# A change to a kernel

A Trainium2 kernel in raw Bass. Each change is traced through the code before it is run; then its result is given, and at the end why.

## The inputs

From the reference program:

~~~python
D_MODEL = 1024
BATCH = 1
SEQ = 512
DEPTH = 2
N_MEM = 256
N_MIXERS = 2
N_A = (DEPTH + 1) // 2
N_B = DEPTH // 2
MIX_WIDTH = D_MODEL
MEM_HEADS = 4
MEM_HEAD_DIM = MIX_WIDTH // 4 // MEM_HEADS
MEM_WIDTH = MEM_HEADS * MEM_HEAD_DIM
MIXER_WIDTH = MIX_WIDTH - MEM_WIDTH
GLA_HEADS = 4
GLA_DV = MIXER_WIDTH // GLA_HEADS
GLA_DK = GLA_DV // 2
GLA_HK = GLA_HEADS * GLA_DK
GLA_GATE_RANK = 16
GLA_GATE_TAU = 16.0
GLA_CHUNK = 64
GLA_IN = 2 * GLA_HK + MIXER_WIDTH + GLA_GATE_RANK + MEM_WIDTH + MIX_WIDTH
DIL_GROUPS = ((128, 1), (512, 4), (2048, 16))
DIL_HEADS = 6
DIL_HEAD_DIM = MIXER_WIDTH // DIL_HEADS
DIL_IN = len(DIL_GROUPS) * 3 * MIXER_WIDTH + MEM_WIDTH + MIX_WIDTH
ROPE_THETA = 500000.0
ROPE_DIM = DIL_HEAD_DIM // 4
NORM_EPS = 1e-6
CTX_LEN = 256
GRID_W = 64
HG_WIDTH = D_MODEL // 2
HG_DIM = 128
HG_HEADS = HG_WIDTH // HG_DIM
CHUNK = 64
DA_WIDTH = D_MODEL // 4
DA_HEADS = 4
DA_V = DA_WIDTH // DA_HEADS
DA_QK = DA_V // 2
Q_BLOCK = 128
FT_GROUPS = 4
def setup_inputs(seed=0):
    out = dict(first_inputs(seed))
    for name, value in second_inputs(seed + 1).items():
        if name != "x":
            out[name + "_2"] = value
    return out
def setup_inputs(seed=0):
    import zlib
    import numpy as np
    out = dict(_drawn_inputs(seed))
    spreads = {}
    factors = {'mem_norm_w': 8.0,
     'norm_w': 2.813,
     'b_gate': 2.694,
     'gla_norm_w': 5.505,
     'norm_g_2': 3.02,
     'hg_lb_logits_2': 8.0,
     'hg_onorm_2': 8.0,
     'da_subln_2': 8.0}
    for name, (base, spread) in spreads.items():
        noise = np.random.default_rng([zlib.crc32(name.encode()), seed]).standard_normal(out[name].shape)
        drawn = base * np.exp(spread * noise) if base else spread * noise
        out[name] = __import__('jax').numpy.asarray(drawn.astype(out[name].dtype))
    for name, factor in factors.items():
        out[name] = (out[name] * factor).astype(out[name].dtype)
    return out
~~~

## The kernel

This version passes the check below. Parts that the changes do not touch are left out, as marked.

~~~python
import math
import itertools
from collections import Counter
from contextlib import ExitStack
import numpy as np
import concourse.bass as bass
from concourse import mybir
F32 = mybir.dt.float32
F32R = mybir.dt.float32r
BF16 = mybir.dt.bfloat16
U16 = mybir.dt.uint16
U32 = mybir.dt.uint32
# ... lines 13 to 40 left out
        lo, hi = CW[name]
# ... lines 42 to 97 left out
        self.steps, self.count = [], Counter()
    def add(self, kind, *key):
        self.count[kind] += 1
        self.steps.append((kind, self.count[kind], key))
        return self.count[kind]
class Ring:
    def __init__(self, *aps):
        self.aps, self.until, self.busy, self.i = list(aps), [() for _ in aps], [False] * len(aps), 0
# ... lines 106 to 116 left out
        self.until[j], self.busy[j] = points, False
# ... lines 118 to 120 left out
    def wait_ge(self, name, value):
        if self.met.get(name, 0) < value:
            self.met[name] = value
            self.o.wait_ge(self.sems(name), value)
    def wait_all(self, points):
        for name, value in points:
            self.wait_ge(name, value)
# ... lines 128 to 131 left out
    def activation(self, out, in_, func, **kw):
        need = ACT_SET.get(func)
        if need is not None and need != self.loaded:
            self.o.preload_act_table_set(need)
            self.loaded = need
        return self.o.activation(out, in_, func, **kw)
# ... lines 138 to 151 left out
    for _ in range(start):
        next(follow, None)
    due = 0
    for _ in lead:
# ... lines 156 to 159 left out
    for _ in follow:
# ... lines 161 to 163 left out
    for _ in lead:
# ... lines 165 to 171 left out
        self.slot, self.view, self.ready, self.until, self.loads = slot, view, ready, until, loads
class Proj:
    def __init__(self, out, pairs, need, until, copies, free, beside=None):
        self.beside = beside
        self.out, self.pairs, self.need, self.until, self.copies, self.free = out, pairs, need, until, copies, free
# ... lines 177 to 181 left out
        self.banks, self.until, self.hn = (0, 1, 2, 3), (), None
# ... lines 183 to 185 left out
        self.pair, self.turn, self.out, self.need, self.vneed = pair, turn, out, [], []
        self.state, self.q_ready, self.steps, self.lv, self.am, self.slots = {}, {}, [], {}, {}, {}
        self.cum, self.kt, self.dec, self.begun, self.multiplied, self.ended, self.gneed = {}, {}, {}, False, False, False, None
def build(nc, A, out, dump=None):
    with ExitStack() as ctx:
        made = {}
        def sem(name):
            if name not in made:
                made[name] = ctx.enter_context(nc.semaphore("s_" + name))
            return made[name]
        PS = ctx.enter_context(nc.psum_tensor("PS", [128, 8, 512], F32))[:, :, :]
        top = [-(-nc.sbuf_base // 32) * 32]
        def at(name, offset, cols, dt=F32):
# ... lines 199 to 204 left out
        BMOD = sb("BMOD", 96)
        MOD = sb("MOD", 2 * 96)
# ... lines 207 to 210 left out
        XC = sb("XC", 2048)
# ... lines 212 to 214 left out
        WR = sb("WR", 2 * 4096)
# ... lines 216 to 218 left out
        AR_AT = top[0]
        ARN = (nc.sbuf_usable_end - AR_AT) // 4
        AR = at("AR", AR_AT, ARN)
        XSP = nc.dram_tensor("x_spill", (128, 6144), F32, kind="Internal").ap()
        class Arena:
            def __init__(self, base=AR, size=ARN, at=0):
                self.at, self.base, self.size = at, base, size
            def get(self, cols):
                assert self.at + cols <= self.size, (self.at, cols, self.size)
                self.at += cols
                return self.base[:, self.at - cols:self.at]
# ... lines 230 to 232 left out
        ident, ones, eps = con("ident"), con("ones"), con("eps")[:, 0:1]
# ... lines 234 to 257 left out
        bank = lambda b: PS[:, b, :]
# ... lines 259 to 262 left out
        P = Plan()
        wslots = {i: WR[:, 4096 * i:4096 * (i + 1)] for i in range(2)}
        wslots.update({f"q{i}": WR[:, 1024 * i:4096] for i in range(4)})
        wuntil, wloads, wturn = {i: () for i in wslots}, Counter(), [0]
# ... lines 267 to 273 left out
        def fence():
            return P.add("fence")
        def load(src, kt, n, slot=None):
            if slot is None:
                slot = wturn[0] % 2
# ... lines 279 to 286 left out
        def load_flat(ap, cols):
            slot = wturn[0] % 2
# ... lines 289 to 293 left out
        def proj(out_, pairs, chunk, need, until, copies, free=(), beside=None, hold=False):
# ... lines 295 to 304 left out
        def count_copies(p):
            for eng, *_ in p.copies:
                count = copies_a if eng == "a" else copies_d
# ... lines 308 to 318 left out
        def tok(act_k, i, chunk, c0, n, ring, need, dst, eng, scale=None, free=(), K=8):
# ... lines 320 to 324 left out
        def feat(act_k, lo, hi, chunk, c0, m, ring, need, dst, eng, scale=None, free=(), K=8):
# ... lines 326 to 357 left out
        P.add("setup")
        ar = Arena()
        KV = ar.get(2 * 1024)
        first_base = ar.at
# ... lines 362 to 370 left out
        def mem_job(m, PB, PT, sring, tring, oring):
# ... lines 372 to 379 left out
            n = P.add("ma_x", m)
# ... lines 381 to 386 left out
            n = P.add("ma_t", m)
            tring.done(j, ("ma_c", n))
            PB.done(jp, ("ma_t", n))
# ... lines 390 to 396 left out
            n = P.add("ma_f", m)
            oring.done(j, ("ma_f", n))
# ... lines 399 to 402 left out
        def project_out(BRv, nb, tiles, gain, extra, W, copies, finish, need=None, r=None, between=None, free=()):
            def turned(i):
                points = []
                for a in range(0, nb, 4):
# ... lines 407 to 413 left out
                    t.n = P.add("turn", t)
                    turn_counts[t.eng] += 1
                    t.done = ("turn_" + t.eng, turn_counts[t.eng])
# ... lines 417 to 420 left out
            got = turned(tiles[0])
            for i in tiles:
                points, got = got, turned(i + 1) if i + 1 in tiles else None
                ps, bs = [], []
                for c, w in enumerate(W):
                    b = 4 + (2 * i + c) % 4
                    steps = proj(bank(b), [(src(k)[:, 128 * i:128 * i + 128], w.view[:, k, :]) for k in range(8)], w, points,
                                 out_until.get(b, ()), copies(i, c, bank(b)), free)
# ... lines 429 to 436 left out
        turn_counts, out_until = Counter(), {}
        def add_x(i, c, bk):
            o = X3[:, i, 512 * c:512 * c + 512]
            return [("d", o, bk, "add")]
        def out_weights(wout):
            return [load(wout[:, 512 * c:512 * c + 512], 8, 512) for c in range(2)]
# ... lines 443 to 451 stand in the diff
                c = len(chunks)
                if c < count:
# ... lines 454 to 490 stand in the diff
        P.add("ld", "gcon", WGU[0:16, :], A["w_gate_up"].rearrange("o a n -> (o a) n"), 0, ())
        P.add("ld", "gcon", R64, A["k_gla"][:, 0:512].bitcast(F32), 0, ())
        P.add("ld", "gcon", CAUSAL, A["k_gla"][:, 512:576], 0, ())
        wa = A["w_in_a"][0]
        split_slot()
        kvs = [[(A["w_memkv"][l][:, lo:lo + 256], 256) for lo in (0, 256)] for l in range(2)]
# ... lines 497 to 500 left out
        def fetch():
            if len(fetched) < len(some):
                ap, n = some[len(fetched)]
                fetched.append(load(ap, 8, n, ("q0", "q2")[len(fetched) % 2]))
# ... lines 505 to 510 left out
        mods = modulation(0, MODH, 7, [1] * 12)
# ... lines 512 to 521 left out
        def steps_of(out_, pairs, w, need, dst, eng, scale=None, free=(), halves=True):
            j, bk, until = fring.take()
            o = out_(bk)
            for p in proj(o, pairs, w, need, until, [(eng, dst, o, scale)], free):
                if halves:
# ... lines 527 to 529 left out
            if not halves:
# ... lines 531 to 534 left out
        def memkv(l, need, between=lambda: None):
            n = len(got)
            w = piece()
            for f in range(2):
                yield from steps_of(lambda bk: bk[:, 0:256], [(w.view[:, k, 128 * f:128 * f + 128], hk(k)[:, 512:768]) for k in range(8)], w, need,
                                    kT[l][:, f, :], eng_of(f), halves=False)
                between()
            w = piece()
            for i in range(2):
                yield from steps_of(lambda bk: bk[:, 0:256], [(hk(k)[:, 512 + 128 * i:640 + 128 * i], w.view[:, k, :]) for k in range(8)], w, need,
                                    vM[l][:, i, :], eng_of(i), halves=False)
# ... lines 546 to 552 left out
        def features(w, c0, m, dst, eng, scale=None):
            yield from steps_of(lambda bk: bk[0:m, 0:512], [(w.view[:, k, c0:c0 + m], hk(k)[:, 0:512]) for k in range(8)], w, ths[5], dst, eng, scale)
        def tokens(dst, eng, free=()):
            w = piece()
            for i in range(4):
                yield from steps_of(lambda bk: bk[:, 0:256], [(hk(k)[:, 128 * i:128 * i + 128], w.view[:, k, :]) for k in range(8)], w, ths[5],
                                    dst(i), eng(i), None, free, halves=False)
        def projections():
            yield from memkv(0, ths[1], next_norm)
            next_norm()
            P.add("setup2")
            yield from features(piece(), 0, 16, GL[0:16, :], "d")
            ready = got[-1:]
            for h in range(4):
                j, bk, until = fring.take()
                n = P.add("gl", h, bk[0:96, :], until, ready)
# ... lines 569 to 650 left out
        for _ in with_some(with_some(projections(), lanes, LANES), mods, 1.4, 5):
            pass
        for _ in with_some(lanes, mods, 1):
            pass
        for _ in mods:
# ... lines 656 to 663 left out
        ar = Arena(at=first_base)
# ... lines 665 to 669 left out
        for _ in range(2):
# ... lines 671 to 694 left out
        def parts_load(p, until=()):
            if p < len(SEQ):
                n = sum(w for _, w, _ in SEQ[p])
                slot = p % 2 if p else "first"
# ... lines 699 to 721 left out
        def three(w, of, c0, n, lo, hi, features=False):
# ... lines 723 to 744 left out
        def rec_bufs(K, V, nt, nd, mask, early, late, products, weights, decays):
            TT = 128 * nt
            def own(get):
                return dict(SP=[Ring(get(nt * V)) for _ in range(nd)], QH=[Ring(get(TT)) for _ in range(nd)], DEC=[Ring(decays.pop()) for _ in range(nd)])
            both = dict(KH=Ring(early(TT)), KT=[Ring(early(K * nt)) for _ in range(nd)], mask_need=mask)
# ... lines 750 to 754 left out
        def prepare(H, before=None):
# ... lines 756 to 910 left out
        for slot in range(2):
# ... lines 912 to 917 left out
        oring.until[0] = out_until[7]
# ... lines 919 to 942 left out
        def gate_job(ring):
            for at_ in range(19, 22):
                w, c0 = parts[at_], 384 * (at_ - 19)
# ... lines 946 to 1060 left out
        for _ in itertools.chain(mems, gates):
# ... lines 1062 to 1143 left out
        for l in range(2):
            both = l == 0
# ... lines 1146 to 1148 left out
            ar = Arena()
# ... lines 1150 to 1221 left out
            for b_ in range(2):
                def get(n, b_=b_):
                    if b_:
                        return X[:, 768 * n:768 * n + 768] if n < 5 else XC[:, 768 * (n - 5):768 * (n - 4)]
                    return EX[:, 768 * n:768 * n + 768] if n < 5 else ar.get(768)
# ... lines 1227 to 1231 left out
            set_until = [(), (("spill", spilled[0]),), ()]
            early, beside = Arena(at=early_at), Arena(at=ar.at, size=early_at)
# ... lines 1234 to 1253 left out
            def project(h, prr=prr, slots=None, after=None, both=both, l=l, sets=sets, heads=heads, th=th, set_until=set_until):
# ... lines 1255 to 1285 left out
                def one(n, lo, hi, last, o, got):
# ... lines 1287 to 1297 left out
                    if slots and last:
                        weights(n + 2)
                late_copies = slots is not None
# ... lines 1301 to 1311 left out
                ng = P.count["hg"]
                if slots is None:
                    w = load([(128 * j, 128, a) for j, a in enumerate(pieces(h)[3:])], 8, 256)
                    ws += [Chunk(w.slot, w.view[:, :, 128 * j:128 * j + 128], w.ready, w.until, ()) for j in range(2)]
                yield
                for i in range(6):
# ... lines 1318 to 1320 left out
                    if i == 4:
                        for d in range(2):
                            P.add("hl", LG[d], ng - 1 + d)
                        H.need += [("hl", P.count["hl"]), ("hg_k", ng), ("hq", nq)] + ([] if both else [("qzero", P.count["qzero"])])
# ... lines 1325 to 1332 left out
                    if i < nt and slots is None:
                        p = proj_now(bk[:, 0:256], [(hk(k)[:, 128 * i:128 * i + 128], w.view[:, k, :]) for k in range(8)], v, th, until, [cv, cg], free,
                                     hold=late_copies)
                    elif i < nt:
                        p = proj_now(bk[:, 0:128], x(v) + x(g), v, [g.ready, *th], until, [cv, cg], free, bk[:, 128:256], hold=late_copies)
                        wuntil[g.slot] = wuntil[v.slot]
# ... lines 1339 to 1343 left out
                if h == 2:
                    early_w[h + 1] = load(pieces(h + 1)[0], 8, 128, slots(h + 1)[0])
# ... lines 1346 to 1348 left out
                H.gneed = ("hv", P.count["hv"])
            def main(h, heads=heads, set_until=set_until):
                def ended():
                    heads[h].ended = True
                    set_until[h % 3] = (("hoe", P.count["hoe"]), ("ho", P.count["ho"]), ("hl_p", heads[h].weighed), ("hl_q", heads[h].weighed))
                yield from recur(heads[h], ended)
            by_quarter = lambda h: [quarters[(5 * h + j) % 2] for j in range(5)]
            def third_set(set_until=set_until):
                split_slot()
                set_until[2] = wuntil[1]
# ... lines 1359 to 1366 left out
            attention_stage(l, [4, 5, 0, 1, 2, 3] if both else [0, 1, 2, 3], QKT, DV, BR, PAs, PTds, SQ, fill)
            for _ in filling:
                pass
            fence()
            for d in range(2):
                P.add("ld", "mask", hb[0]["mask"][d].bitcast(U16), A["k_mask"][:, 512 * d:512 * d + 512], P.count["fence"], ())
            levels_first(heads[0])
            preps = [prepare(heads[h + 1], heads[h]) for h in range(3)] + [iter(())]
            early_w[2] = load(pieces(2)[0], 8, 128, by_quarter(2)[0])
            flow = itertools.chain(*[project(h, prr=hturn, slots=by_quarter, after=heads[0] if h == 3 else None) for h in (2, 3)])
            spare = ["q0"]
            def freed(heads=heads, spare=spare):
# ... lines 1379 to 1392 stand in the diff
            P.add("ld", "spill", X, XSP[:, 0:4096], n, (("spill", spilled[0]),))
            spilled[0] += 16
            if both:
                P.add("ld", "spill", XC, XSP[:, 4096:6144], n, ())
                spilled[0] += 16
            xneed = [("spill", spilled[0])]
            TT = 128 * nt
            LO_AT, WC_AT, AC_AT = AR_AT + 4 * 6144, AR_AT + 4 * 12288, AR_AT + 4 * 18432
            HH = [at(f"HI{l}", HT_AT, 6144, F32R).rearrange("p (k n) -> p k n", k=8)[:, :, 0:TT], k3(at(f"LO{l}", LO_AT, 8 * TT, F32R), 8)]
            WC = at(f"WC{l}", WC_AT, 3 * 2048, F32R)
            AC = at(f"AC{l}", AC_AT, 8 * TT, F32R)
            assert 18432 + 8 * TT <= ARN
            Yf = AR[:, 0:nt * 1024].rearrange("p (i n) -> p i n", i=nt)
            SQs, TMs, DGs = ([AR[:, 18432 + 1024 * j + 512 * c:18944 + 1024 * j + 512 * c] for c in range(2)] for j in range(3))
            hn = [HNB, AR[:, 21504:22528]]
            tmps = [AR[:, 22528 + 512 * c:23040 + 512 * c] for c in range(2)]
# ... lines 1409 to 1418 left out
            def after_y(i, ps, bs, GV=GV, rows=rows, xneed=xneed, SQs=SQs, TMs=TMs, items=items, hn=hn, tmps=tmps, HH=HH, cols=cols, cneed=cneed, l=l):
                next(rows, None)
                gneed = [("rr_a", rr_counts["a"]), ("rr_d", rr_counts["d"])]
                n = P.add("rs", [bank(b) for b in bs], [p.n for p in ps], SQs, TMs, xt(i), GV[:, 0 if i < 4 else 1, :], [*gneed, *xneed])
# ... lines 1423 to 1439 left out
            fspans = [(0, 512), (512, 768)] if both else [(0, 512)]
# ... lines 1441 to 1446 left out
            def convert(kind, b, c):
# ... lines 1448 to 1453 left out
                if c == (3 if kind == "up" else 1):
                    wuntil[w.slot] = (("cv_d", n),)
# ... lines 1456 to 1464 left out
            drn = banks(6, 7) if both else banks(4, 5, 6, 7)
            ufree = {b_: [*tr.until[b_], *(("norm_m", 2 * items[-1].n),)] if b_ < 2 else [("norm_m", 2 * items[-1].n)] if b_ < 4 else list(out_until[b_]) for b_ in range(6)}
            for b_, j in zip((6, 7) if both else (4, 5, 6, 7), range(4)):
# ... lines 1468 to 1508 left out
            for kind, b, c in sched:
# ... lines 1510 to 1531 left out
                elif c == 0:
                    for _ in gating:
                        pass
                    halves = [conv.pop((kind, b, c_)) for c_ in range(2)]
# ... lines 1536 to 1538 left out
                    def ending(halves=halves, b=b, ja=ja, ac=ac, an=an, done={}, nu=tuple(x for b_ in (2, 3) for x in ufree[b_]), both=both, nt=nt, down=down,
                               Yf=Yf, GF=GF, fneed=fneed, yat=yat, JUNK=JUNK, hn1=hn1, cols=cols, cneed=cneed, ths=ths):
                        for i in range(nt + 3):
                            if i < nt:
                                for c_, (j, o, ready) in enumerate(halves):
                                    down(i, c_, b, o, ready, ac, an)
                            if 1 <= i <= nt:
                                done[i - 1] = add_normed(Yf[:, i - 1, :], i - 1, GF, [*fneed, ("dn_d", yat[i - 1, 0]), ("dn_d", yat[i - 1, 1])], JUNK)
                                if not both:
                                    P.add("store", i - 1, done[i - 1])
                            if both and 2 <= i <= nt + 1:
# ... lines 1550 to 1553 left out
                            if both and i >= 3:
# ... lines 1555 to 1559 left out
                    if not both:
                        for _ in follow:
                            pass
                    if both:
# ... lines 1564 to 1567 left out
        def pe_program(e):
            mm = lambda o, l, r, start, stop: e.o.matmul(o, l, r, start=start, stop=stop, skip_group_check=True)
            def turn(bk, ins):
                for i, a in enumerate(ins):
                    m = e.o.transpose(bk[0:a.shape[1], 128 * i:128 * i + a.shape[0]], a, ident[0:a.shape[0], 0:a.shape[0]])
                return m
# ... lines 1574 to 1577 left out
            def setup(n):
                e.wait_ge("const", CONST_N)
                turn(bank(0), [VR[0:VTOT, :], BR_[0:96, :], GR[0:4, 0:96], GR[0:5, 128:256]]).then_inc(sem("set_pe"))
            def fence(n):
                e.o.drain().then_inc(sem("fence"))
                e.wait_ge("fence", 4 * n)
            def norm2(n, v):
                for hf in range(2):
# ... lines 1586 to 1590 left out
                    turn(bank(v.banks[(u - 1) % len(v.banks)]), [hn[:, 128 * (4 * hf + k):128 * (4 * hf + k + 1)] for k in range(4)]).then_inc(sem("norm_t"))
            def pj0(n, p):
                e.wait_all(p.need)
                e.wait_all(p.until)
                half = len(p.pairs) // 2
                for k in range(half):
                    mm(p.out, *p.pairs[k], k == 0, False)
            def pj1(n, p):
                half = len(p.pairs) // 2
                out, first = (p.out, 0) if p.beside is None else (p.beside, half)
                for k in range(half, len(p.pairs)):
# ... lines 1602 to 1607 left out
            def ma_t(n, m):
                e.wait_ge("ma_e", n)
                e.wait_all(m.tb_until)
                turn(m.tb, [m.p[:, 128 * j:128 * j + 128] for j in range(2)]).then_inc(sem("ma_t"))
            def ma_o(n, m):
                e.wait_ge("ma_c", n)
                e.wait_all(m.ob_until)
                group(m.ob[:, 0:64], [(m.t[:, 128 * j:128 * j + 128], m.v[j]) for j in range(2)]).then_inc(sem("ma_o"))
            def turn_(n, t):
# ... lines 1617 to 1636 stand in the diff
                e.wait_ge("gcon", 48)
                mm(bk, WGU[0:16, 96 * h:96 * h + 96], GL[0:16, :], True, True).then_inc(sem("gl_p"))
            def hp3(n, H, d, a, b, kh, kt, bk, until, kt_until, ready):
                e.wait_ge(*ready)
                e.wait_all(until)
                turn(bk, [kh[0:H.K, 128 * i:128 * i + 128] for i in range(a, b)]).then_inc(sem("hp_t"))
            def hp4(n, H, some, bk, until):
# ... lines 1644 to 1667 left out
            def ho(n, H, i, bk, until):
# ... lines 1669 to 1676 left out
                for t in range(2):
                    for d in range(len(H.dirs)):
                        if i + t in H.state[d]["at"]:
                            e.wait_ge(*H.state[d]["at"][i + t])
# ... lines 1681 to 1687 left out
            def g3(n, g, bk, until):
                e.wait_ge("g_o", n)
                e.wait_all(until)
                turn(bk, [g.lg[:, 128 * i:128 * i + 128] for i in range(4)]).then_inc(sem("g_t"))
# ... lines 1692 to 1700 left out
            def g5(n, g, to, until, u):
                e.wait_ge(*g.turned)
# ... lines 1703 to 1708 left out
            def g6(n, g, i, bk, until):
                o = lambda t, lo: bk[lo:lo + 64, 192 * t:192 * t + 192]
                e.wait_ge(*g.masked)
                e.wait_ge(*g.at[3 if i == 0 else 6])
# ... lines 1713 to 1722 left out
            def qturn(n, ins, tb, until, ready, to, eng, free):
                e.wait_ge(*ready)
                e.wait_all(until)
                turn(tb, ins).then_inc(sem("qturn_p"))
# ... lines 1727 to 1732 left out
            def da_t(n, a, x, lo, hi, tb, until, eng):
                e.wait_ge("da_e", x)
                e.wait_all(until)
                turn(tb, [a.p[:, 128 * j:128 * j + 128] for j in range(lo, hi)]).then_inc(sem("da_t"))
# ... lines 1737 to 1744 left out
            def df_s(n, a):
                e.wait_ge("df_e", 2 * (n - 1))
                for lo, hi in a.spans:
                    b = 0 if lo == a.spans[0][0] else 1
                    for m_ in range(2):
                        m = e.o.matmul(bank(2 * m_ + b)[:, 0:hi - lo], a.q[m_], a.k[m_][:, lo:hi], start=True, stop=True)
                m.then_inc(sem("df_s"))
            def df_t(n, a):
# ... lines 1753 to 1755 left out
                for lo in range(0, a.nk, 4):
                    m = turn(bank(4 + lo // 4), [a.p[:, 128 * j:128 * j + 128] for j in range(lo, min(a.nk, lo + 4))])
                m.then_inc(sem("df_t"))
            def df_o(n, a):
                e.wait_ge("df_c", n)
                group(bank(5)[:, 256:320], [(a.t[:, 128 * j:128 * j + 128], a.v[j]) for j in range(a.nk)]).then_inc(sem("df_o"))
# ... lines 1762 to 1783 left out
            return dict(setup=setup, fence=fence, norm2=norm2, pj0=pj0, pj1=pj1, ma_s=ma_s, ma_t=ma_t, ma_o=ma_o, turn=turn_, mod_m=mod_m, mod_t=mod_t,
                        gl=gl, hp3=hp3, hp4=hp4, hl3=hl3, ho=ho, g3=g3, g4=g4, g5=g5, g6=g6, qturn=qturn, da_s=da_s, da_t=da_t, da_o=da_o, rr=rr, df_s=df_s,
                        df_t=df_t, df_o=df_o, up=up, dn=dn, dump=dumped(e))
        def act_program(e):
            def rstd(st, n, count, name, v):
                e.wait_ge(name, v)
                e.activation(st[:, n:2 * n], st[:, 0:n], ACT.Ln, scale=1.0 / count, bias=eps).then_inc(sem(name))
                e.wait_ge(name, v + 1)
                e.activation(st[:, n:2 * n], st[:, n:2 * n], ACT.Exp, scale=-0.5).then_inc(sem(name))
            def setup(n):
                e.wait_ge("const", CONST_N)
            def setup2(n):
# ... lines 1796 to 1804 left out
            def fence(n):
                e.o.drain().then_inc(sem("fence"))
                e.wait_ge("fence", 4 * n)
            def norm1(n, v):
# ... lines 1809 to 1814 left out
            def norm2(n, v):
                if v.split:
                    for hf in range(2):
# ... lines 1818 to 1823 left out
                        e.activation(hi, k3(v.tmps[hf]), ACT.Copy).then_inc(sem("norm_h"))
            def pj1(n, p):
                if not p.hold:
                    pjc(n, p)
            def pjc(n, p):
                for eng, to, bk, scale in p.copies:
                    if eng == "a":
                        e.wait_ge("pj", p.n)
                        e.wait_all(p.free)
                        e.activation(to, bk, ACT.Copy, scale=1.0 if scale is None else scale).then_inc(sem("pj_a"))
            def ma_x(n, m):
                st = stat(4, 8, n)
# ... lines 1836 to 1841 stand in the diff
                if t.eng == "a":
                    e.wait_ge("turn_p", n)
                    for j, (to, bk, scale) in enumerate(t.copies):
                        c = e.activation(to, bk, ACT.Copy, scale=1.0 if scale is None else scale)
                    c.then_inc(sem("turn_a"))
            def gl(n, h, bk, until, ready):
                z, m = LGA[0:96, h, :], TMP[0:96, :]
# ... lines 1849 to 1855 left out
            def hp1(n, H, d, kh, kh_until, dec, dec_until, qh, qh_until):
# ... lines 1857 to 1866 left out
            def hp3(n, H, d, a, b, kh, kt, bk, until, kt_until, ready):
                K = H.K
# ... lines 1869 to 1872 left out
                e.activation(o, i3, ACT.Copy).then_inc(sem("hp_v"))
# ... lines 1874 to 1892 left out
            def g3(n, g, bk, until):
                e.wait_ge("g_t", n)
                o = g.KT.rearrange("p (i n) -> p i n", i=4)
                e.activation(o, bk.rearrange("p (i n) -> p i n", i=4)[:, :, 0:96], ACT.Copy).then_inc(sem("g_v"))
# ... lines 1897 to 1904 left out
            def qturn(n, ins, tb, until, ready, to, eng, free):
                if eng == "a":
# ... lines 1907 to 1909 left out
                    e.activation(to, tb[:, 0:128 * w].rearrange("p (g n) -> p g n", g=w), ACT.Copy).then_inc(sem("qturn_a"))
# ... lines 1911 to 1915 left out
            def da_t(n, a, x, lo, hi, tb, until, eng):
                if eng == "a":
                    e.wait_ge("da_t", n)
                    e.wait_all(a.t_until)
                    e.activation(a.t[:, 128 * lo:128 * hi], tb[:, 0:128 * (hi - lo)], ACT.Copy).then_inc(sem("da_ca"))
# ... lines 1921 to 1925 left out
            def rr(n, gv, dg, g, bk, until, eng):
                if eng == "a":
                    e.wait_ge("rr_p", n)
                    e.activation(gv, bk, ACT.Copy).then_inc(sem("rr_a"))
# ... lines 1930 to 1950 left out
            def df_t(n, a):
                e.wait_ge("df_t", n)
                e.wait_ge("df_o", n - 2)
                for lo in range(0, a.nk, 4):
                    hi = min(a.nk, lo + 4)
                    m = e.activation(a.t[:, 128 * lo:128 * hi], bank(4 + lo // 4)[:, 0:128 * (hi - lo)], ACT.Copy)
# ... lines 1957 to 1973 left out
            def cvh(n, hi, src, ready, until):
                e.wait_ge(*ready)
                e.wait_all(until)
                e.activation(hi, src, ACT.Copy).then_inc(sem("cv_a"))
            def gt(n, v, pg, pu, up_n, until, late, a_until):
                e.wait_ge("up", up_n)
                e.wait_all(until)
                e.activation(v, pg, ACT.Silu).then_inc(sem("gt_s"))
                if late:
                    gt_end(n, late, a_until)
            def gt_end(n, late, a_until):
                hi, lo, v, m, _ = late
# ... lines 1986 to 1992 stand in the diff
            tt, ts, stt, copy = e.o.tensor_tensor, e.o.tensor_scalar, e.o.scalar_tensor_tensor, e.o.tensor_copy
            def setup(n):
                e.wait_ge("set_pe", 1)
                bk = bank(0)
                copy(VEC[:, 0:VTOT], bk[:, 0:VTOT]).then_inc(sem("set_d"))
                copy(BMOD, bk[:, 128:224]).then_inc(sem("set_d"))
                copy(MISC[0:96, 0:4], bk[0:96, 256:260]).then_inc(sem("set_d"))
                copy(MISC[:, 4:9], bk[:, 384:389]).then_inc(sem("set_d"))
                e.wait_ge("set_d", 4)
            def setup2(n):
                for l in range(2):
                    ts(MISC[:, 7 + l:8 + l], MISC[:, 7 + l:8 + l], 1.0 - LIN[l], None, ALU.mult).then_inc(sem("set_d"))
                e.wait_ge("more", 16 * len(MORE_LOADS))
# ... lines 2006 to 2037 left out
            def fence(n):
                e.o.drain().then_inc(sem("fence"))
                e.wait_ge("fence", 4 * n)
            def norm1(n, v):
# ... lines 2042 to 2044 left out
            def norm2(n, v):
                for hf in range(2):
# ... lines 2047 to 2049 left out
                    gb = v.g[:, ks].unsqueeze(2).broadcast_to([128, 4, 128])
# ... lines 2051 to 2054 left out
                    tt(to, k3(bank(v.banks[(u - 1) % len(v.banks)])), gb, ALU.mult).then_inc(sem("norm_m"))
                    if v.b is not None:
                        bb = v.b[:, ks].unsqueeze(2).broadcast_to([128, 4, 128])
                        e.wait_ge("norm_m", u)
                        tt(to, to, bb, ALU.add).then_inc(sem("norm_b"))
# ... lines 2060 to 2065 left out
            def pj1(n, p):
                if not p.hold:
                    pjc(n, p)
            def pjc(n, p):
                for eng, to, bk, scale in p.copies:
                    if eng == "d":
# ... lines 2072 to 2075 left out
                        elif scale is None:
                            c = copy(to, bk)
# ... lines 2078 to 2080 left out
            def ma_x(n, m):
                st = stat(4, 8, n)
                e.wait_ge("ma_s", n)
                e.wait_ge("ma_f", n - 8)
# ... lines 2085 to 2087 left out
            def ma_t(n, m):
# ... lines 2089 to 2091 left out
                e.wait_ge("ma_t", n)
                e.wait_all(m.t_until)
                copy(m.t[:, 0:256], m.tb[:, 0:256]).then_inc(sem("ma_c"))
            def ma_f(n, m):
# ... lines 2096 to 2098 left out
                ts(m.o, m.ob[:, 0:64], st[:, 3:4], None, ALU.mult).then_inc(sem("ma_f"))
            def ga(n, b, g):
                e.wait_ge("ga_a", n)
                tt(b, b, g, ALU.mult).then_inc(sem("ga_d"))
            def turn_(n, t):
                if t.eng == "d":
                    e.wait_ge("turn_p", n)
# ... lines 2106 to 2130 stand in the diff
                ts(z, bk, NBG[:, h:h + 1], None, ALU.add).then_inc(sem("gl_z"))
                e.wait_ge("gl_a", 3 * n)
                ts(z, z, 0.0, 1.0 / 16.0, ALU.min, ALU.mult).then_inc(sem("gl_m"))
                e.wait_ge("gl_m", n)
                stt(z, m, -1.0 / 16.0, z, ALU.mult, ALU.add).then_inc(sem("gl_l"))
            def hp1(n, H, d, kh, kh_until, dec, dec_until, qh, qh_until):
                k, lg, rev, order = H.dirs[d]
# ... lines 2138 to 2145 left out
                tt(kh.rearrange("p (i n) -> p i n", n=128), end.broadcast_to([K, nt, 128]), b3, ALU.subtract).then_inc(sem("hp_s"))
# ... lines 2147 to 2149 left out
            def hp5(n, H, a, d, r, g):
# ... lines 2151 to 2153 left out
                if a == 0:
                    e.wait_all(H.state[d]["until"])
                    copy(s3[:, nx, :], r).then_inc(sem("hp_u"))
                else:
                    e.wait_ge(*H.state[d]["at"][i])
                    e.wait_ge("hp_d", DEC_N[id(H), d])
                    stt(s3[:, nx, :], s3[:, i, :], H.dec[d][0:H.K, i:i + 1], r, ALU.mult, ALU.add).then_inc(sem("hp_u"))
            def hl1(n, H, i, d, xb, until):
                k, lg, rev, order = H.dirs[d]
                K = H.K
# ... lines 2164 to 2167 left out
                for l in range(7):
                    h = 64 >> l
                    v = lambda a: a.rearrange("p (n t h) -> p n t h", t=2, h=h)
                    b4 = v(lg[:, lo:hi])
                    ref = b4[:, :, 1, 0:1] if rev else b4[:, :, 0, h - 1:h]
                    s = tt(v(x3[:, l, :])[:, :, 0 if rev else 1, :], b4[:, :, 0 if rev else 1, :], ref.broadcast_to([K, 128 // h, h]), ALU.subtract)
# ... lines 2174 to 2182 left out
            def hl4(n, H, d, L, M, m_until, Am, a_until):
                rev = H.dirs[d][2]
                mk = H.b["mask"][rev].bitcast(BF16).unsqueeze(1).broadcast_to([128, 2, 512])
# ... lines 2186 to 2188 left out
                tt(M.rearrange("p (t n) -> p t n", t=2), L["S"], mk, ALU.mult).then_inc(sem("hl_z"))
# ... lines 2190 to 2204 left out
            def g1(n, g):
                e.wait_ge("gcon", 48)
                e.wait_all(g.lneed)
                e.o.tensor_tensor_scan(g.lg, R64[0:96, :], g.lg, 0.0, ALU.mult, ALU.add).then_inc(sem("g_c"))
            def g2(n, g):
# ... lines 2210 to 2214 left out
                tt(c8(g.lg), c8(g.k), c8(g.E)[:, :, 63:64].broadcast_to([96, 8, 64]), ALU.mult).then_inc(sem("g_o"))
            def g4(n, g, bk, until):
# ... lines 2217 to 2219 left out
                e.o.copy_predicated(g.A, CAUSAL.unsqueeze(1).broadcast_to([128, 4, 64]), bk[:, 0:256].rearrange("p (i n) -> p i n", i=4)).then_inc(sem("g_a"))
            def g5(n, g, to, until, u):
                e.wait_ge("g_p", n)
                c0 = min(to)
                if c0:
                    e.wait_ge(*g.at[c0 - 1])
                for c, r in to.items():
                    if c == 0:
                        copy(g.SP[:, 1, :], r).then_inc(sem("g_u"))
                    else:
                        e.wait_ge("g_u", u + c - c0)
# ... lines 2231 to 2256 left out
            def qturn(n, ins, tb, until, ready, to, eng, free):
                if eng == "d":
# ... lines 2259 to 2261 left out
                    copy(to, tb[:, 0:128 * w].rearrange("p (g n) -> p g n", g=w)).then_inc(sem("qturn_d"))
            def da_x(n, a):
# ... lines 2264 to 2268 left out
                for gg in range(3):
                    c0, wd = 128 * offs[gg], 128 * a.ns[gg]
                    stt(a.p[:, c0:c0 + wd], sall[:, gg, 0:wd], 128.0 ** -0.5, DM[:, ends[gg] - wd:ends[gg]], ALU.mult, ALU.add).then_inc(sem("da_k"))
# ... lines 2272 to 2276 left out
            def da_t(n, a, x, lo, hi, tb, until, eng):
# ... lines 2278 to 2281 left out
                if eng == "d":
                    e.wait_ge("da_t", n)
                    e.wait_all(a.t_until)
                    copy(a.t[:, 128 * lo:128 * hi], tb[:, 0:128 * (hi - lo)]).then_inc(sem("da_cd"))
# ... lines 2286 to 2296 left out
            def rg(n, cl, dg, c):
                e.wait_ge("rr_c", c)
                e.wait_ge("rr_p", n - 2)
                tt(k3(dg), ident.unsqueeze(1).broadcast_to([128, 4, 128]), cl.unsqueeze(2).broadcast_to([128, 4, 128]), ALU.mult).then_inc(sem("rr_g"))
            def rr(n, gv, dg, g, bk, until, eng):
                if eng == "d":
                    e.wait_ge("rr_p", n)
                    copy(gv, bk).then_inc(sem("rr_d"))
# ... lines 2305 to 2341 left out
            def df_o(n, a):
                e.wait_ge("df_o", n)
                copy(a.o, bank(5)[:, 256:320]).then_inc(sem("df_y"))
# ... lines 2345 to 2350 left out
            def df_f(n, a):
                e.wait_ge("df_q", 4 * n)
                v = a.rows.rearrange("p (h n) -> p h n", h=4)
                tt(v, v, stat(44, 8, n)[:, 4:8].unsqueeze(2).broadcast_to([128, 4, 64]), ALU.mult)
# ... lines 2355 to 2373 left out
                hi, lo, v, m, _ = late
                e.wait_ge("gt_h", m)
                tt(lo, v, hi.bitcast(F32), ALU.subtract).then_inc(sem("gt_l"))
            def dn(n, o, ac, tk, bk, need, y, first, before):
                e.wait_ge("dn", n)
                if first:
                    copy(y, bk).then_inc(sem("dn_d"))
# ... lines 2381 to 2387 stand in the diff
        def pool_program(e):
            tt = e.o.tensor_tensor
            def fence(n):
                e.o.drain().then_inc(sem("fence"))
                e.wait_ge("fence", 4 * n)
            def hp2(n, H, d, kh, qh):
                e.wait_ge("hp_x", n)
                tt(qh, H.q, qh, ALU.mult).then_inc(sem("hp_p"))
            def hl1(n, H, i, d, xb, until):
                k, lg, rev, order = H.dirs[d]
                K = H.K
# ... lines 2399 to 2402 left out
                for l in range(7):
                    h = 64 >> l
                    v = lambda a: a.rearrange("p (n t h) -> p n t h", t=2, h=h)
                    b4 = v(lg[:, lo:hi])
                    ref = b4[:, :, 1, 0:1] if rev else b4[:, :, 0, h - 1:h]
                    s = tt(v(x3[:, l, :])[:, :, 1 if rev else 0, :], ref.broadcast_to([K, 128 // h, h]), b4[:, :, 1 if rev else 0, :], ALU.subtract)
# ... lines 2409 to 2424 left out
            return dict(fence=fence, hp2=hp2, hl1=hl1, hl2=hl2, g2=g2, an=an, dump=dumped(e))
        def sp_program(e):
            def setup(n):
# ... lines 2428 to 2430 left out
            def inputs(n):
                for i in range(2):
                    e.o.dma_start(X3[:, 2 * i:2 * i + 2, :], A["x"][:, 256 * i:256 * i + 256, :].rearrange("o (i p) n -> p (o i) n", p=128)).then_inc(sem(f"x{i}"), 16)
                for to, src in MORE_LOADS:
                    e.o.dma_start(to, src).then_inc(sem("more"), 16)
# ... lines 2436 to 2439 left out
            def ld(n, name, to, src, fences, need):
                e.wait_ge("fence", 4 * fences)
                e.wait_all(need)
                e.o.dma_start(to, src).then_inc(sem(name), 16)
            def dump_(n, to, src, fences):
                e.wait_ge("fence", 4 * fences)
# ... lines 2446 to 2449 left out
            def stored(n):
                e.wait_ge("out", 64)
                e.wait_ge("dump", 16 * P.count["dump"])
            return dict(setup=setup, inputs=inputs, load=load, ld=ld, dump=dump_, store=store, stored=stored)
# ... lines 2454 to 2479 left out
        for engine, wrap, program in ((nc.tensor, Queue, pe_program), (nc.scalar, ActQueue, act_program),
                                      (nc.vector, Queue, dve_program), (nc.gpsimd, Queue, pool_program), (nc.sync, Queue, sp_program)):
# ... lines 2482 to 2506 left out
~~~

## The check

Each version is built for the chip and then run in the instruction-level simulator with its race detector on. The run must end, and the outputs must be finite and agree with the reference within bounds. A version can fail by a data race, a semaphore race, a deadlock, NaN or inf, wrong values, a read of memory that it has not written, or a refusal by the build. The simulator fills memory that was never written with NaN and refuses most reads of bytes that still belong to an earlier tile. The race detector takes semaphore waits and drains, with what follows from them, as order. Queue order serves between TensorE's matmuls and transposes, except in the row-tile case below; on another engine it does not order a compute instruction's write after an earlier compute instruction's read, whatever the distance. It also counts as data races, when nothing orders them, two engines on one PSUM bank and 32-partition quadrant, reads included; two matmuls from different row tiles of one tiling mode into one bank and quadrant; and two Pool instructions in which different Q7 cores both read or both write the same 16 partitions, the cores being counted from each operand's start partition. A wait on an engine's compute instruction covers its earlier compute instructions. Most reads of SBUF or PSUM bytes last written under another tensor's name are refused, padding included.

## Change 1, to the kernel above

~~~diff
--- before.py
+++ after.py
@@ -443,9 +443,8 @@
         def gates_applied(BRv, G):
             ns = [P.add("ga", BRv[:, i, :], G[:, i, :]) for i in range(4)]
             return {i: ("ga_d", n) for i, n in enumerate(ns)}
-        def modulation(l, half, b, slots, ahead=0, until=(), width=512, more=lambda: None):
-            bk = bank(b)[:, 0:128]
-            P.add("mod_0", bk, until)
+        def modulation(l, halves, b, slots, width=512, more=lambda: None):
+            P.add("mod_0", bank(b))
             count = 6144 // width
             chunks = []
             def chunk(slot=None):
@@ -454,37 +453,34 @@
                     chunks.append(load(A["w_mod_2"][l][:, width * c:width * c + width], 8, width, slot or slots[c]))
             chunk()
             yield
-            for c in range(count):
-                w = chunks[c]
-                n = P.add("mod_m", w, bk, P.count["mod_0"], width)
-                wuntil[w.slot] = (("mod_m", n),)
-                if c >= ahead:
+            for c0 in range(0, count, 4):
+                for q in range(4):
+                    w = chunks[c0 + q]
+                    n = P.add("mod_m", w, bank(b)[:, 128 * q:128 * q + 128], P.count["mod_0"], P.count["mod_d"], width)
+                    wuntil[w.slot] = (("mod_m", n),)
                     chunk(w.slot if width == 256 else None)
                     extra = more()
                     if extra:
                         chunk(extra)
+                    for _ in range(7 if width == 256 else 4):
+                        yield
+                P.add("mod_h", halves, bank(b), n)
+                yield
+                P.add("mod_t", halves, bank(b))
                 yield
                 if width == 256:
                     yield
-                P.add("mod_h", half, bk)
-                yield
-                P.add("mod_t", half, bank(b)[:, 128:256])
-                yield
-                if width == 256:
+                P.add("mod_d", l, c0, bank(b), width)
+                yield
+                if width == 512:
                     yield
-                    yield
-                P.add("mod_d", l, c, bank(b)[:, 128:256], width)
-                yield
-                if c < ahead:
-                    chunk()
-                yield
         ar = Arena(at=first_base)
         BR1 = ar.get(4096).rearrange("p (i n) -> p i n", i=4)
         QM1 = ar.get(1024).rearrange("p (f n) -> p f n", f=2)
         qkf = ar.get(8 * 512).rearrange("p (f n) -> p f n", f=8)
         VG = ar.get(4 * 768).rearrange("p (i n) -> p i n", i=4)
         LGA = ar.get(4 * 512).rearrange("p (f n) -> p f n", f=4)
-        R64, CAUSAL, MODH = ar.get(512), ar.get(64).bitcast(U32), ar.get(128)
+        R64, CAUSAL, MODH = ar.get(512), ar.get(64).bitcast(U32), [ar.get(512)]
         PBs, PTs = [ar.get(256) for _ in range(4)], [ar.get(256) for _ in range(4)]
         gbufs = [dict(E=ar.get(512), KT=ar.get(384), SP=ar.get(8 * 192), A=ar.get(256)) for _ in range(2)]
         GL, WGU, TMP = XC[:, 0:512], XC[:, 512:896], XC[:, 1024:1536]
@@ -1379,14 +1375,14 @@
                 if heads[3].gneed and spare:
                     wuntil["q0"] = (*wuntil["q0"], *wuntil["q1"])
                     return spare.pop()
-            mods = modulation(1, XC[:, 1536:1664], 7, ["q2"] * 24, 0, width=256, more=freed) if both else iter(())
+            mods = modulation(1, [XC[:, 1536:1664], WR[:, 7936:8192], AR[:, early.at:early.at + 128]], 7, ["q2"] * 24, width=256, more=freed) if both else iter(())
             for h in range(4):
                 together(with_some(with_some(main(h), mods, MODS[h]), flow, FLOW[l]), preps[h], RATE[l][h], 1)
             carried_end()
             for _ in mods:
                 pass
             join_slot()
-            wuntil[1] = set_until[2]
+            wuntil[1] = (*set_until[2], ("mod_t", P.count["mod_t"]))
             W = out_weights(A["w_out_2"][l])
             fence()
             n = P.count["fence"]
@@ -1617,20 +1613,20 @@
                 e.wait_all(t.need)
                 e.wait_all(t.until)
                 turn(t.bk, t.ins).then_inc(sem("turn_p"))
-            def mod_m(n, w, bk, zero, width):
+            def mod_m(n, w, bk, zero, turned, width):
                 e.wait_ge(*w.ready)
                 e.wait_ge("mod_0", zero)
                 e.wait_ge("cond", 2)
-                e.wait_ge("mod_d", n - 1)
+                e.wait_ge("mod_d", turned)
                 ks = width // 64
                 for k in range(ks):
                     for j in range(4):
                         kj, c0 = (k, 128 * j) if width == 512 else (k + 4 * (j // 2), 128 * (j % 2))
                         m = mm(bk[32 * j:32 * j + 2, :], CV[:, kj, :], w.view[:, kj, c0:c0 + 128], k == 0, k == ks - 1)
                 m.then_inc(sem("mod_m"))
-            def mod_t(n, half, t):
+            def mod_t(n, halves, t):
                 e.wait_ge("mod_h", n)
-                e.o.transpose(t, half, ident).then_inc(sem("mod_t"))
+                turn(t, [h[:, lo:lo + 128] for h in halves for lo in range(0, h.shape[1], 128)]).then_inc(sem("mod_t"))
             def gl(n, h, bk, until, ready):
                 e.wait_all(until)
                 e.wait_all(ready)
@@ -1836,6 +1832,14 @@
                 e.wait_ge("ma_m", n)
                 e.wait_all(m.p_until)
                 e.activation(m.p[:, 0:256], m.s[:, 0:256], ACT.Exp, bias=st[:, 1:2], scale=0.125, accum_out=st[:, 2:3]).then_inc(sem("ma_e"))
+            def mod_h(n, halves, bk, m):
+                e.wait_ge("mod_m", m)
+                e.wait_ge("mod_t", n - 1)
+                lo = 0
+                for h in halves:
+                    a = e.activation(h, bk[:, lo:lo + h.shape[1]], ACT.Copy)
+                    lo += h.shape[1]
+                a.then_inc(sem("mod_h"))
             def ga(n, b, g):
                 e.activation(g, g, ACT.Silu).then_inc(sem("ga_a"))
             def turn_(n, t):
@@ -1986,7 +1990,7 @@
                 e.wait_ge("gt_m", m)
                 e.wait_all(a_until)
                 e.activation(hi, v, ACT.Copy).then_inc(sem("gt_h"))
-            return dict(setup=setup, setup2=setup2, fence=fence, norm1=norm1, norm2=norm2, pj1=pj1, pjc=pjc, ma_x=ma_x, ga=ga, turn=turn_, gl=gl, hp1=hp1, hp3=hp3,
+            return dict(setup=setup, setup2=setup2, fence=fence, norm1=norm1, norm2=norm2, pj1=pj1, pjc=pjc, ma_x=ma_x, mod_h=mod_h, ga=ga, turn=turn_, gl=gl, hp1=hp1, hp3=hp3,
                         hl1=hl1, ho=ho, g1=g1, g3=g3, g6=g6, qturn=qturn, da_x=da_x, da_t=da_t, fnorm=fnorm, rr=rr, an=an, rs=rs, df_x=df_x, df_t=df_t, df_q=df_q,
                         hg=hg, hq=hq, hl=hl, hv=hv, cvh=cvh, gt=gt, gt_end=gt_end, dump=dumped(e))
         def dve_program(e):
@@ -2106,25 +2110,21 @@
                     for to, bk, scale in t.copies:
                         c = copy(to, bk) if scale is None else ts(to, bk, scale, None, ALU.mult)
                     c.then_inc(sem("turn_d"))
-            def mod_0(n, bk, until):
-                e.wait_all(until)
+            def mod_0(n, bk):
                 e.o.memset(bk, 0.0).then_inc(sem("mod_0"))
-            def mod_h(n, half, bk):
-                e.wait_ge("mod_m", n)
-                e.wait_ge("mod_t", n - 1)
-                copy(half, bk).then_inc(sem("mod_h"))
             def mod_d(n, l, c, t, width):
                 w = width // 128
-                o = MOD[:, 96 * l + 2 * w * c:96 * l + 2 * w * c + 2 * w].rearrange("p (j c) -> p j c", c=2)
-                bb = BMOD[:, 48 * l + w * c:48 * l + w * c + w].unsqueeze(2).broadcast_to([128, w, 2])
-                t4 = t.rearrange("p (j e) -> p j e", j=4)[:, :, 0:2]
+                o = MOD[:, 96 * l + 2 * w * c:96 * l + 2 * w * (c + 4)].rearrange("p (j c) -> p j c", c=2)
+                bb = BMOD[:, 48 * l + w * c:48 * l + w * (c + 4)].unsqueeze(2).broadcast_to([128, 4 * w, 2])
                 e.wait_ge("mod_t", n)
                 if width == 256:
-                    tt(o, t4[:, 0:2], bb, ALU.add).then_inc(sem("mod_e"))
-                    e.wait_ge("mod_e", c + 1)
-                    tt(o, t4[:, 2:4], o, ALU.add).then_inc(sem("mod_d"))
+                    t5 = t.rearrange("p (q h j e) -> p q h j e", q=4, h=2, j=2)[:, :, :, :, 0:2]
+                    o4, b4 = (a.rearrange("p (q j) c -> p q j c", q=4) for a in (o, bb))
+                    tt(o4, t5[:, :, 0], b4, ALU.add).then_inc(sem("mod_e"))
+                    e.wait_ge("mod_e", c // 4 + 1)
+                    tt(o4, t5[:, :, 1], o4, ALU.add).then_inc(sem("mod_d"))
                 else:
-                    tt(o, t4, bb, ALU.add).then_inc(sem("mod_d"))
+                    tt(o, t.rearrange("p (j e) -> p j e", j=16)[:, :, 0:2], bb, ALU.add).then_inc(sem("mod_d"))
             def gl(n, h, bk, until, ready):
                 z, m = LGA[0:96, h, :], TMP[0:96, :]
                 e.wait_ge("gl_p", n)
@@ -2381,7 +2381,7 @@
                 else:
                     e.wait_ge("dn_d", before)
                     tt(y, y, bk, ALU.add).then_inc(sem("dn_d"))
-            return dict(setup=setup, setup2=setup2, fence=fence, norm1=norm1, norm2=norm2, pj1=pj1, pjc=pjc, ma_x=ma_x, ma_t=ma_t, ma_f=ma_f, ga=ga, turn=turn_, mod_0=mod_0, mod_h=mod_h, mod_d=mod_d,
+            return dict(setup=setup, setup2=setup2, fence=fence, norm1=norm1, norm2=norm2, pj1=pj1, pjc=pjc, ma_x=ma_x, ma_t=ma_t, ma_f=ma_f, ga=ga, turn=turn_, mod_0=mod_0, mod_d=mod_d,
                         gl=gl, hp1=hp1, hp2=hp2, hp5=hp5, hl1=hl1, hl2=hl2, hl4=hl4, hoe=hoe, gz=gz, g1=g1, g2=g2, g4=g4, g5=g5, g7=g7, rope_d=rope_d, rope_a=rope_a, qturn=qturn,
                         da_x=da_x, da_t=da_t, da_o=da_o, fnorm=fnorm, rr_c=rr_c, rg=rg, rr=rr, cols=cols, an=an, rs=rs, df_x=df_x, df_w=df_w, df_o=df_o, df_q=df_q,
                         df_f=df_f, qzero=qzero, hg2=hg2, cvl=cvl, gt=gt, gt_end=gt_end, dn=dn, dump=dumped(e))
~~~

### Trace

1. The hunks in order.
- `modulation`: parameters are now `halves, b, slots, width, more`. `mod_0` clears all of `bank(b)`. Chunks go in groups of four, at bank columns `128*q`. There is one `mod_h`, `mod_t` and `mod_d` per group.
- `MODH` grows from 128 columns to a list holding one 512-column buffer.
- Second call: three pieces, `XC[:, 1536:1664]`, `WR[:, 7936:8192]` and `AR[:, early.at:early.at + 128]`. `wuntil[1]` gains a `mod_t` point.
- PE: `mod_m` waits on a passed `mod_d` count, and `mod_t` becomes four transposes through `turn`.
- ACT: new `mod_h`, entered in its dict.
- DVE: `mod_0` without `until`, `mod_h` removed, `mod_d` reads a whole bank. The dict follows.

2. Do the arguments match?
- `P.add("mod_m", w, bank(b)[...], P.count["mod_0"], P.count["mod_d"], width)` meets `mod_m(n, w, bk, zero, turned, width)`.
- `P.add("mod_h", halves, bank(b), n)` meets `mod_h(n, halves, bk, m)`.
- `mod_t(n, halves, t)` and `mod_d(n, l, c, t, width)` match as well.
- The first call `modulation(0, MODH, 7, [1] * 12)` is unchanged and positional. It supplies l, halves, b and slots, with `MODH` now a list.
- The removed `until` was not given by either printed call, so no wait is lost.

3. Trips, first modulation (width 512, count 12).
- c0=0: `mod_m` n=1..4, turned=0, then `mod_h` 1 with m=4, `mod_t` 1, `mod_d` 1.
- c0=4: n=5..8, turned=1.
- c0=8: n=9..12, turned=2, ending with `mod_d` 3.
- Does `chunks[c0 + q]` exist each time? One `chunk()` runs before the loop and one after each `mod_m`, so chunk c+1 is appended before it is used. `if c < count` stops at 12.
- Before each reload, `wuntil[w.slot] = (("mod_m", n),)` protects the weights being read.

4. Trips, second modulation (width 256, count 24).
- `mod_m` runs 13..36, and `mod_h`, `mod_t` and `mod_d` run 4..9.
- `mod_h` 4 waits `mod_t >= 3`, already reached.
- `mod_e` is raised only at width 256. c0=0,4,..,20 gives `c // 4 + 1` = 1..6, which matches one increment per group.
- `mod_m` 13 takes `P.count["mod_0"]`=2 and turned=3.
- With `freed`, an extra chunk enters `q0`. Both slots then reload themselves, and `chunks` stays in order.
- Could a cycle form? Each printed wait between these steps points to an earlier step of the same plan: `mod_m` before `mod_h` before `mod_t` before `mod_d` before the next group. None closes.

5. Bank 7 between engines.
- The DVE memset is awaited by PE: `e.wait_ge("mod_0", zero)`.
- ACT reads after `e.wait_ge("mod_m", m)`, where m is the group's last matmul. That also covers the memset by chaining.
- PE transposes write after `e.wait_ge("mod_h", n)`. The increment sits on the last of up to three activations, and a wait on an engine's compute instruction covers its earlier compute instructions.
- DVE reads after `mod_t` n, and PE writes the next group after `mod_d`. No pair in this loop is unordered.

6. Written bits: does a later q lose an earlier sum?
- The Trainium skill's PSUM page says a first matmul clears bits, not data, over the whole bank in the written quadrants. Group q=0 is finished before q=1 starts with `k == 0`, so its data remain and nothing more is added to it.
- Inside one q, the four j outputs lie in four different quadrants. A start for j=1 therefore does not clear j=0, and k=1.. adds where the bit is set.
- All operands use 128 contraction rows, so these are column tiles and not different row tiles.

7. Do stale rows matter?
- After the first group the bank holds transposed data on all 128 partitions. The next matmuls rewrite only rows 32j and 32j+1 of each column block.
- `mod_h` copies the other rows too. They are finite, since the whole bank was cleared and later held only sums and their transposes.
- They land in columns 32j+2..32j+31 of each block, and `mod_d` takes only `0:2`. No output sees them.
- The clear had to widen to 512 columns because ACT reads them all; the new `mod_0` does so.

8. `turn` with the new list.
- One 512-wide half gives four 128-wide slices. The three pieces give 1+2+1, also four.
- Each transposes 128 by 128 into `128 * i`. Piece order equals the `lo` order of `mod_h`, so piece i holds chunk c0+i.

9. `mod_d` indices.
- Width 512: w=4, and `o` is 2·4·4=32 columns, viewed as [128,16,2]. The bank, split j=16 with e=32, gives [128,16,2]. Column 128q+32j goes to entry 4q+j, which is right.
- Width 256: `mod_m` puts j as K half j//2 and column block j%2. The split `(q h j e)` = 4·2·2·32 = 512 agrees.
- `t5[:, :, 0]` is [128,4,2,2]; `o4` and `b4` are [128,4,2,2].
- The last trip c=20 covers 4·20..4·24 = 80..96 of `MOD`'s layer and 40..48 of `BMOD`'s.
- Is the operand legal? It has three free dims, q step 128, j step 32 and e step 1. The skill's DVE operand page gives `tensor_tensor` three 3-D patterns, and its SBUF page says the step/count pairs exclude the partition. Each add has one PSUM input. The second add waits `mod_e` before reading `o`.

10. Buffers of the second call.
- `XC` up to 1536 is the second head set's; 1536:1664 was the old buffer.
- `WR[:, 7936:8192]` is the end of slot 1. 4096 + 5·768 = 7936, so five 768-column pieces would leave exactly these 256 columns. The third set's own `get` is left out.
- Earlier weight reads in slot 1 precede the `fence()` after `filling`, and ACT waits on it.
- Later reload: `wuntil[1] = (*set_until[2], ("mod_t", P.count["mod_t"]))`. All of `mods` has run by then, so the count is 9. `mod_t` 9 follows `mod_h` 9, so the DMA follows both the reads and the writes.
- The `AR` piece lies just past the `early` arena's last allocation. Its limit and neighbours are left out. Any later renamed users of it come after the next `fence()`.
- Each piece is written by ACT and read by PE under one name.

11. Space for `MODH`.
- Printed gets from `first_base` 2048: BR1 4096, QM1 1024, qkf 4096, VG 3072, LGA 2048, R64, CAUSAL and MODH 1088, PBs and PTs 2048, gbufs 5376. The sum is 24896 columns, formerly 24512.
- `assert 18432 + 8 * TT <= ARN` with TT=768 shows ARN is at least 24576, which does not reach 24896. Several `sb` sizes are left out, so ARN cannot be formed. This stays open as a risk.

12. Other users of the counts.
- `mod_d` now ends at 3 and 9 instead of 12 and 36. Whether the readers of `MOD` wait on a `mod_d` count is on lines left out. A fixed number there would hang, while a value taken from `P.count` would follow the change.
- The wider memset touches bank 7 columns 256:512. The bank was already taken whole by the old matmul and transpose areas in collision terms, and a fence precedes the second clear.

13. Weighing. The printed chain closes on every engine, and the index arithmetic agrees at both widths. The riskiest new access is ACT's write into `WR[:, 7936:8192]`. It is closed ahead by the fence and behind by the `mod_t` point in `wuntil[1]`. What remains open is the arena size (a refusal) and a fixed `mod_d` wait (a hang), and no printed line shows either. The forecast is a pass.

Verdict before the run: it passes the check (chance of passing: 80 in 100).

### Result

The version passed the check. It also gave the right result on a Trainium2 chip.

## Why change 1 passed

A near version failed with a data race:

~~~text
RaceCondition: Single-core race (core 0)
WRITE(WR_58) without proper synchronization with prior op WRITE(WR_58) which is Activation instruction #835, but this WRITE is only synchronized with Activation instructions through #829. The current op is SDMA packets on HWDGE queue of SP (qSPDynamicHW) engines 0,1,2,3,4,5,6,7,8,9,10,11,12,13,14,15 (#176 on engine 0).
Prior Instruction I-16778 : ACT Activation out=[dt.float32@WR_58_set+7936:[[8192, 128], [1, 256]]] in=[dt.float32@PS_set+3712:[[4096, 128], [1, 256]], 0, 1, 0] func=ActivationFunctionType.Copy 
[cut]
~~~

From that version to this one:

~~~diff
--- before.py
+++ after.py
@@ -1383,5 +1383,5 @@
                 pass
             join_slot()
-            wuntil[1] = set_until[2]
+            wuntil[1] = (*set_until[2], ("mod_t", P.count["mod_t"]))
             W = out_weights(A["w_out_2"][l])
             fence()
~~~

The easiest place to break is the new middle buffer, `WR[:, 7936:8192]`. `mod_h` on ACT fills it, and it lies in weight slot 1 (columns 4096 to 8191). After the generator is drained, `W = out_weights(A["w_out_2"][l])` loads weights before the following `fence()`. A load into slot 1 has only its listed wait points, and the waits that SP has already passed, to order it.

The line that keeps it right is `wuntil[1] = (*set_until[2], ("mod_t", P.count["mod_t"]))`. All groups have been added by then, so the count is the last `mod_t`. That transpose waits for `mod_h` n, whose increment sits on the group's last activation and covers the earlier ones. One wait thus covers both ACT's writes and PE's reads.

The near version had `wuntil[1] = set_until[2]`, which carries only head-set points. Its message names the pair: I-16778, an ACT Copy to `WR_58_set+7936`, 256 wide, from PSUM offset 3712 (bank 7, column 128, the second piece), against an SP DMA write synchronised through #829 but not #835. That the DMA is the `out_weights` load is likely, as the message does not name its plan step. The deciding rule comes from the check: semaphore waits and drains, with what follows from them, make order.

The trace in hindsight. Step 10 decided it: it followed the slot 1 reload through `mod_t` 9 back to `mod_h` 9, and step 13 named this as the riskiest access. The sum in step 11 recounts to 24896 columns, and the indices in step 9 end at 96 and 48. The pass settles the open doubts for this build: the arena holds the larger `MODH`, no reader hangs on an old `mod_d` number, and the `AR` piece races with nothing. The trace named four places that rested on left-out lines: the third set's five 768-column pieces and the neighbours of the `AR` piece in step 10, the `sb` sizes behind ARN in step 11, and the readers of `MOD` in step 12.

To carry over. When a change places scratch data in the tail of a weight slot, check that the slot's next load waits on the last reader of that scratch, and that this reader in turn follows its writer, especially where the load comes before the next fence.
